# A change to a kernel

A Trainium2 kernel in raw Bass. Each change is traced through the code before it is run; then its result is given, and at the end why.

## The inputs

From the reference program:

~~~python
D_MODEL = 1024
BATCH = 1
SEQ = 512
DEPTH = 2
N_MIXERS = 4
HEAD_DIM = 64
ROPE_THETA = 500000.0
ROT_DIM = HEAD_DIM // 4
Q_BLOCK = 128
A_HEADS = 16
A_KV_HEADS = 4
A_WINDOW = 128
B_HEADS = 16
B_Q_RANK = 384
B_KV_RANK = 256
B_NOPE = 64
B_ROPE = 32
B_V = 64
C_HEADS = 16
C_KV_HEADS = 4
C_CMP_LEN = 32
C_CMP_STRIDE = 16
C_CMP_HIDDEN = 128
C_SEL_LEN = 64
C_N_SEL = 16
C_WINDOW = 512
D_HEADS = 8
D_SUB = 64
M_GROUPS = 4
M_PER_GROUP = 8
M_EXPERTS = M_GROUPS * M_PER_GROUP
M_TOPK = 2
M_HIDDEN = 512
LN_EPS = 1e-5
RMS_EPS = 1e-6
D_MIX = D_MODEL
N_GROUPS = 4
GROUP_WIDTH = D_MIX // N_GROUPS
N_HEADS_GROUP = GROUP_WIDTH // HEAD_DIM
CONF_KERNEL = 31
SHORT_KERNEL = 3
FFN_KERNEL = 3
D_FF = 2816
BLOCK_Q = 128
RET_CHUNK = 128
ROPE_BASE = 10000.0
NORM_EPS = 1e-6
N_IN_SLICES = 12
D_IN = N_IN_SLICES * GROUP_WIDTH
_drawn_inputs = setup_inputs
def setup_inputs(seed=0):
    out = dict(first_inputs(seed))
    for name, value in second_inputs(seed + 1).items():
        if name != "x":
            out[name + "_2"] = value
    return out
def setup_inputs(seed=0):
    import zlib
    import numpy as np
    out = dict(_drawn_inputs(seed))
    spreads = {}
    factors = {'b_q_norm': 7.01, 'b_kv_norm': 3.987, 'conf_dw_b_2': 2.848, 'conf_ln_b_2': 5.999}
    for name, (base, spread) in spreads.items():
        noise = np.random.default_rng([zlib.crc32(name.encode()), seed]).standard_normal(out[name].shape)
        drawn = base * np.exp(spread * noise) if base else spread * noise
        out[name] = jnp.asarray(drawn.astype(out[name].dtype))
    for name, factor in factors.items():
        out[name] = (out[name] * factor).astype(out[name].dtype)
    return out
~~~

## The kernel

This version passes the check below. Parts that the changes do not touch are left out, as marked.

~~~python
import math
from contextlib import ExitStack
import numpy as np
import concourse.bass as bass
from concourse import mybir
F32, BF16, I32, U32 = mybir.dt.float32, mybir.dt.bfloat16, mybir.dt.int32, mybir.dt.uint32
F32R = mybir.dt.float32r
ALU = mybir.AluOpType
ACT = mybir.ActivationFunctionType
AX = mybir.AxisListType
P = 128
SEQ = 512
D = 1024
NT = SEQ // P
ND = D // P
HD = 64
NEG = -1.0e30
DEPTH = 2
# ... lines 19 to 21 left out
B_HEADS, B_QR, B_KVR, B_NOPE, B_ROPE, B_V = 16, 384, 256, 64, 32, 64
GROUPS, PER_GROUP, TOPK, HIDDEN = 4, 8, 2, 512
EXPERTS = GROUPS * PER_GROUP
# ... lines 25 to 50 left out
C_END = C_MASKS + P
# ... lines 52 to 62 left out
    for st in starts:
# ... lines 64 to 94 left out
class Stage:
    def __init__(self, nc, name):
        self.nc, self.name, self.ctx, self.sem_ctx, self.sems = nc, name, ExitStack(), ExitStack(), []
# ... lines 98 to 105 left out
class Link:
    def __init__(self, eng, sem):
        self.eng, self.sem, self.n = eng, sem, 0
# ... lines 109 to 117 left out
class Core:
    def __init__(self, nc, a, out):
        self.nc, self.a, self.out, self.stale = nc, a, out, []
        self.resid = nc.alloc_sbuf_tensor("resid", [P, NT, D], F32)
        self.cst = nc.alloc_sbuf_tensor("cst", [P, C_END], F32)
        self.identb = nc.alloc_sbuf_tensor("identb", [P, P], BF16)
        self.maskab = nc.alloc_sbuf_tensor("maskab", [P, 2 * P], BF16)
# ... lines 125 to 131 stand in the diff
        for st in self.stale:
            for s in st.sems:
                eng.sem_clear(s)
    @property
    def early(self):
        return self.hT[:, :, :].rearrange("p (n a) s -> p n (a s)", n=2)
    def free_stale(self):
# ... lines 139 to 147 stand in the diff
    def ident(self):
        return self.const(C_ID)
def rope_tile(k, dve, link, raw, rot, tables, tmp, rotated):
# ... lines 151 to 153 left out
class Split:
    def __init__(self, st, name, shape):
        self.hi, self.lo = st.sb(name + "_hi", shape, F32R), st.sb(name + "_lo", shape, F32R)
# ... lines 157 to 160 left out
class Plan:
    def __init__(self, k, name, at):
        self.nc, self.name, self.at = k.nc, name, at
    def put(self, name, kb, shape, dt=F32):
        end = int(kb * 1024) + math.prod(shape[1:]) * (2 if dt == BF16 else 4)
        assert int(kb * 1024) % 32 == 0 and self.at + end <= self.nc.sbuf_usable_end, (name, self.at + end)
        return self.nc.alloc_sbuf_tensor_at(f"{self.name}_{name}", shape, dt, offset=self.at + int(kb * 1024))
    def split(self, name, hi_kb, lo_kb, shape):
        return self.put(name + "_hi", hi_kb, shape, F32R), self.put(name + "_lo", lo_kb, shape, F32R)
    def row(self, kb, tensors):
        out, at = [], int(kb * 1024)
# ... lines 172 to 175 left out
class Routing:
    def __init__(self, st, plan, hT, in_blk_kb, in_slot_kb, le_kb, xs_kb, first_kb, then_kb):
        self.hT = hT
# ... lines 179 to 184 left out
        self.ys = plan.put("ys", le_kb - 2, [P, 2, 512], F32R)
        self.sel, self.iota = plan.put("sel", first_kb, [P, SEQ], F32R), plan.put("iota", first_kb + 2, [P, SEQ])
# ... lines 187 to 342 left out
class AfterMix:
    def __init__(self, st, plan, name, gain_kb, small_kb):
        self.gain, self.shift = plan.put(name + "gain", gain_kb, [P, D]), plan.put(name + "shift", gain_kb + 4, [P, D])
        self.gains_at = 32
        self.stats, self.mv, self.lnv, self.rs, self.eps = plan.row(small_kb, [
            (name + n, shape, F32) for n, shape in (("stats", [P, NT, 2, 6]), ("mv", [P, NT, 2]), ("lnv", [P, NT]), ("rs", [P, NT]), ("eps", [P, 1]))])
        (self.gain_in, self.out_made, self.evacuated, self.counted, self.var_ready, self.logged, self.rooted, self.gained, self.normed) = (
            st.sem(name + n) for n in ("gain_in", "out_made", "evacuated", "counted", "var_ready", "logged", "rooted", "gained", "normed_x"))
# ... lines 351 to 353 left out
    def add(self, k, dve, t, half, bank):
        n = 2 * t + half
        part = k.resid[:, t, half * 512:(half + 1) * 512]
        dve.wait_ge(self.out_made, n + 1)
        dve.scalar_tensor_tensor(part, part, ALPHA, k.ps[:, bank, :], ALU.mult, ALU.add).then_inc(self.evacuated, 1)
        dve.wait_ge(self.evacuated, n + 1)
        dve.bn_stats(self.stats[:, t, half, :], part).then_inc(self.counted, 1)
# ... lines 361 to 371 stand in the diff
        act.wait_ge(self.logged, t + 1)
        act.activation(self.rs[:, t:t + 1], self.lnv[:, t:t + 1], ACT.Exp, scale=-0.5).then_inc(self.rooted, 1)
    def norm(self, k, dve, t):
        self.centre(k, dve, t)
        self.finish(k, dve, t)
    def centre(self, k, dve, t):
        if t == 0:
            dve.wait_ge(self.gain_in, self.gains_at)
        dve.wait_ge(self.var_ready, t + 1)
        dve.scalar_tensor_tensor(k.resid[:, t, :], k.resid[:, t, :], self.mv[:, t, 0:1], self.gain[:, :], ALU.subtract, ALU.mult).then_inc(self.gained, 1)
    def finish(self, k, dve, t):
        x = k.resid[:, t, :]
        dve.wait_ge(self.rooted, t + 1)
        dve.wait_ge(self.gained, t + 1)
        dve.scalar_tensor_tensor(x, x, self.rs[:, t:t + 1], self.shift[:, :], ALU.mult, ALU.add).then_inc(self.normed, 1)
    def turn(self, k, pe, rt, t):
        pe.wait_ge(self.normed, t + 1)
        if t:
            pe.wait_ge(rt.taken[0], t)
            pe.wait_ge(rt.taken[1], t)
        for j in range(ND):
            ins = pe.transpose(k.ps[:, 4 + j // 4, (j % 4) * P:(j % 4 + 1) * P], k.resid[:, t, j * P:(j + 1) * P], k.ident)
# ... lines 394 to 414 stand in the diff
WIN_UNITS = [(0, 0, 0), (1, 0, 0), (0, 0, 1), (1, 0, 1), (0, 1, 0), (1, 1, 0), (0, 1, 1), (1, 1, 1),
             (2, 0, 0), (2, 0, 1), (2, 1, 0), (2, 1, 1), (3, 0, 0), (3, 0, 1), (3, 1, 0), (3, 1, 1)]
WIN_DONE = [max(u for u, (n, _, _) in enumerate(WIN_UNITS) if n == t) + 1 for t in range(NT)]
def window_layer(k, base, layer, r, weights):
    st = Stage(k.nc, "win")
    plan = Plan(k, "win", base)
# ... lines 421 to 423 left out
    raw = plan.put("raw", 80, [P, 2, 2048])
    o = [plan.split(f"o{t}", 96 + 8 * t, 100 + 8 * t, [P, ND, P]) for t in range(NT)]
    qT, kT, v = plan.put("q", 128, [P, ND, SEQ]), plan.put("k", 144, [P, 2, SEQ]), plan.put("v", 148, [P, NT, GW])
# ... lines 427 to 433 stand in the diff
        "ident_in", "cst_in", "tab_in", "sink_in", "cast", "x_turned", "x_hi", "x_lo", "hi_made", "lo_made", "proj", "v_kept", "bare_kept",
        "rotated", "placed", "scored", "maxed", "expd", "normed", "turned", "turned_kept", "mixed", "o_hi", "o_lo", "cleared", "half_hi", "half_lo", "chain", "upper_used"))
    x_in, loaded = [st.sem(f"x{t}") for t in range(NT)], [st.sem(f"loaded{n}") for n in range(2)]
    a = k.a
    K, V, Q, O = 0, 1, 2, 6
# ... lines 439 to 444 left out
    cols = lambda t: slice(t * P, (t + 1) * P)
# ... lines 446 to 452 left out
    with k.nc.Block(no_gpsimd_drain=True) as block:
        @block.sync
        def _(sp):
            def load(p):
# ... lines 457 to 462 left out
                elif p < O:
                    gp, half = (p - Q) // 2, (p - Q) % 2
                    for g in range(2):
                        at = HD * (8 * gp + 4 * g + 2 * half)
                        sp.dma_start(dst.rearrange("p (g j c) -> p g j c", g=2, j=ND)[:, g],
                                     a["a_w_in"][0, :, at:at + 2 * HD].rearrange("(j p) c -> p j c", p=P)).then_inc(loaded[p % 2], 16)
                else:
                    gp, half = (p - O) // 2, (p - O) % 2
                    for g in range(2):
                        row = HD * (8 * gp + 4 * g + 2 * half)
# ... lines 473 to 708 left out
            def high(p):
                free = {3: 2, 4: 6, 5: 8, 6: 10, 7: 12, 8: 14, 9: 14}
                if p in free:
                    act.wait_ge(proj, free[p])
                act.wait_ge(loaded[p % 2], loads_of(p))
                act.activation(laid(p, pieces[p][0][:, :]), as_read(p), ACT.Copy).then_inc(hi_made, 1)
# ... lines 715 to 816 left out
            def split_low(t):
                dve.wait_ge(x_hi, t + 1)
                dve.tensor_tensor(x[1][:, :, cols(t)], by_column(t), x[0][:, :, cols(t)].bitcast(F32), ALU.subtract).then_inc(x_lo, 1)
# ... lines 820 to 946 left out
    def __init__(self, nc, name):
        self.slots = nc.alloc_sbuf_tensor(f"{name}_slots", [P, 2, COLS], F32)
        self.weight, self.token = self.slots[:, 0, :], self.slots[:, 1, :]
        self.take = nc.alloc_sbuf_tensor(f"{name}_take", [P, COLS], I32)
        self.expert = nc.alloc_sbuf_tensor(f"{name}_expert", [1, COLS], I32)
        self.blocks = nc.alloc_sbuf_tensor(f"{name}_blocks", [1, 1], I32)
        self.early_in = nc.alloc_semaphore(f"{name}_early_in")
        self.rows_in = nc.alloc_semaphore(f"{name}_rows_in")
        self.x_dram = nc.dram_tensor(f"{name}_x", (SEQ, D), F32, kind="Internal").ap()
        self.half_rows = self.x_dram.rearrange("s (h d) -> (s h) d", h=2)
class ExpertWeights:
    def __init__(self, k, st):
        self.k = k
        more = st.sb("weights", [P, WEIGHT_SETS - 1, 6, 2048])
        sets = [k.ring[:, :, :]] + [more[:, s] for s in range(WEIGHT_SETS - 1)]
        self.gate_up = [[w[:, 2 * m:2 * m + 2, :].rearrange("p s (j c) -> p (s j) c", c=HIDDEN) for m in range(2)] for w in sets]
        self.down = [w[:, 4:6, :].rearrange("p s (j c) -> p (s j) c", c=D) for w in sets]
        self.loaded = [[st.sem(f"loaded{s}_{c}") for c in range(6)] for s in range(WEIGHT_SETS)]
        self.ahead = [st.sem(f"ahead{c}") for c in range(2)]
        self.used = [[st.sem(f"used{s}_{c}") for c in range(6)] for s in range(WEIGHT_SETS)]
    def load(self, sp, layer, s, e, before, chunks=range(6)):
# ... lines 968 to 989 left out
def for_each_block(eng, n, body, turns_done=0):
# ... lines 991 to 995 left out
    with eng.Fori(0, n) as q:
        body(LAST_SET, q + TURNS, q + (EXPERTS - 1))
def experts(k, layer, r, rt, weights, early, held, cl):
    st = Stage(k.nc, f"moe{layer}")
# ... lines 1000 to 1006 stand in the diff
         "tick_sp", "tick_pool", "tick_pe", "chain", "expert_set", "grown", "first_hi"))
# ... lines 1008 to 1010 left out
    loaded, used = weights.loaded, weights.used
    count = dict(min_val=1, max_val=MAX_BLOCKS - EXPERTS + 1)
    TURN, GATE, DOWN, UP_BANK = 0, 1, 2, 3
    gate_out = lambda rows: k.ps[rows, GATE, 256:512]
    turned = k.ps[:, TURN:GATE + 1, 0:256]
# ... lines 1016 to 1018 left out
    with k.nc.Block(no_gpsimd_drain=True) as block:
        @block.sync
        def _(sp):
# ... lines 1022 to 1064 left out
        def _(pe):
# ... lines 1066 to 1085 left out
            def gate_up(s, times, c, ahead):
                out, piece = (gate_out, up_out)[c // 2], piece_in(s, times, c, ahead)
                for i in range(4):
                    j = 4 * (c % 2) + i
# ... lines 1090 to 1096 stand in the diff
                    wait_then_tick(pe, parts_made, 3 * b + 4, tick_pe)
# ... lines 1098 to 1104 stand in the diff
                    gate_up(s, times, c, ahead)
                    if c == 1 and later(b):
                        combine(b - 1, 0)
# ... lines 1108 to 1126 left out
            for s in range(WEIGHT_SETS):
                body(s, 0, s)
# ... lines 1129 to 1136 stand in the diff
            act.preload_act_table_set("silu_and_others")
            k.clear_stale(act)
            def body(s, times, b):
                act.wait_ge(used[s][1], times + 1)
                act.activation(silu[:, :], gate_out(every), ACT.Silu).then_inc(silued, 1)
                act.wait_ge(used[s][5], times + 1)
                for h in range(2):
# ... lines 1144 to 1153 stand in the diff
            link = Link(dve, chain)
            dve.sem_inc(parts_made, 1)
            dve.wait_ge(rows_turned, 1)
            dve.tensor_copy(xsT[:, :, :].rearrange("p (c i) s -> p c (i s)", c=2), turned).then_inc(xsT_kept, 1)
# ... lines 1158 to 1163 left out
            def add(b, t):
                row = k.resid[:, t, :].rearrange("p (h c) -> p h c", h=2)
                dve.wait_ge(combined, 4 * b + t + 1)
                dve.tensor_tensor(row, row, sums(t), ALU.add).then_inc(added, 1)
            def body(s, times, b):
# ... lines 1169 to 1183 left out
                dve.tensor_scalar(sel[:, :], iota[:, :], slot[:, 1, :], None, ALU.is_equal).then_inc(parts_made, 1)
                for h in range(2):
                    high, low = slice(64 * h, 64 * h + 64), slice(64 - 64 * h, P - 64 * h)
                    dve.wait_ge(ys_kept, 2 * b + h + 1)
                    dve.tensor_tensor(ys[low, h, :], k.ps[high, DOWN, :], ys[high, h, :].bitcast(F32), ALU.subtract).then_inc(parts_made, 1)
            for s in range(WEIGHT_SETS):
# ... lines 1190 to 1196 stand in the diff
DOWN_CUTS = (0, 256, 512, B_QR + B_KVR + B_ROPE)
def down_piece(k, p):
    return k.a["b_w_down"][0, :, DOWN_CUTS[p]:DOWN_CUTS[p + 1]].rearrange("(j p) c -> p j c", p=P), ND
LAT_UNITS = [(n, g) for n in range(NT) for g in range(4)]
def latent_layer(k, base, layer, cl, r, weights):
    st = Stage(k.nc, "lat")
    plan = Plan(k, "lat", base)
    x = plan.split("x", 0, 16, [P, ND, SEQ])
    downs = cl.split + [plan.split("d2", 64, 69, [P, 1280])]
    raw = plan.put("raw", 80, [P, 2, 2048])
# ... lines 1207 to 1215 left out
    outs = [plan.split(f"w_o{c}", 16 + 16 * c, 24 + 16 * c, [P, 2048]) for c in range(4)]
    sq, rstd = plan.put("sq", 176, [P, SEQ]), plan.put("rstd", 142, [P, SEQ])
    hT = plan.put("hT", 96, [P, ND, SEQ])
# ... lines 1219 to 1225 stand in the diff
        st.sem(n) for n in (
            "tab_in", "small_in", "fresh", "cleared", "hi_made", "lo_made", "x_turned", "x_hi", "x_lo", "down", "c_kept", "squared", "summed",
            "logged", "rooted", "scaled", "c_hi", "c_lo", "up", "bare_kept", "rotated", "placed", "kr_made", "q_kept", "k_kept", "v_kept", "scored",
            "maxed", "expd", "normed", "turned", "turned_kept", "mixed", "o_hi", "o_lo", "chain", "upper_used"))
    loaded = [st.sem(f"loaded{n}") for n in range(2)]
    a = k.a
    DOWN, UQ, UKV, O = 0, 3, 6, 8
# ... lines 1233 to 1241 left out
    cols = lambda t: slice(t * P, (t + 1) * P)
    units = LAT_UNITS
    scale = (B_NOPE + B_ROPE) ** -0.5
# ... lines 1245 to 1258 left out
    split = lambda p: UQ <= p < O
    def done_of(p):
        return sum(2 if split(n) else 1 for n in range(p + 1))
# ... lines 1262 to 1269 left out
    with k.nc.Block(no_gpsimd_drain=True) as block:
        @block.sync
        def _(sp):
            def load(p):
# ... lines 1274 to 1286 left out
                sp.dma_start(dst, src).then_inc(loaded[p % 2], 16)
            def keep_rows(t):
                sp.wait_ge(am.normed, t + 1)
                sp.dma_start(r.x_dram[t * P:(t + 1) * P, :], k.resid[:, t, :]).then_inc(rt.x_out, 16)
            with k.nc.allow_non_contiguous_dma(reason="640 gains, one to a partition"):
                sp.dma_start(gains[:, 0:3], a["b_q_norm"][0].rearrange("(j p) -> p j", p=P)).then_inc(small_in, 16)
# ... lines 1293 to 1298 stand in the diff
            for p in range(4, O + 4):
                load(p)
# ... lines 1301 to 1303 left out
            sp.wait_ge(lo_made, done_of(O + 3))
# ... lines 1305 to 1322 left out
        def _(pool):
# ... lines 1324 to 1332 left out
        def _(pe):
# ... lines 1334 to 1338 left out
            def down_tile(m, part):
                p = m // 2
                pe.wait_ge(lo_made, done_of(p))
                hi, lo = [y[:, 0:size(p)].rearrange("p (j c) -> p j c", j=ND) for y in downs[p]]
                at = m * P - cuts[p]
                for j in range(ND):
                    ins = split_matmul(pe, k.ps[0:down_rows(m), m, part], [y[:, j, at:at + down_rows(m)] for y in (hi, lo)], [y[:, j, part] for y in x],
                                       j == 0, j == ND - 1)
                return ins
# ... lines 1348 to 1399 left out
            def turn(u, second):
                n, g = units[u]
                done = turns_to(u) + second
                pe.wait_ge(normed, u + 1)
                if done:
                    pe.wait_ge(turned_kept, done)
                for kt in range(2 * second, min(2 * second + 2, n + 1)):
                    for i in range(4):
                        ins = pe.transpose(k.ps[:, 4 + kt % 2, i * P:(i + 1) * P], probs[:, i, cols(kt)], k.ident)
                ins.then_inc(turned, 1)
            def mix(u):
# ... lines 1411 to 1415 left out
                for pair in range(2):
                    for kt in range(n + 1):
                        for half in range(2):
                            i = 2 * pair + half
                            at = B_V * (4 * g + i)
# ... lines 1421 to 1423 left out
            def out_part(t, e):
# ... lines 1425 to 1434 left out
                for j in range(2 * quarter, 2 * quarter + 2):
                    if t == 0 and half == 0 and j % 2 == 0:
                        pe.wait_ge(lo_made, done_of(O + j // 2))
# ... lines 1438 to 1440 left out
                    ins.then_inc(am.out_made, 1)
# ... lines 1442 to 1454 stand in the diff
            for m in range(6):
                down_tile(m, second if m < 4 else slice(0, SEQ)).then_inc(down, 1)
# ... lines 1457 to 1507 left out
        def _(act):
# ... lines 1509 to 1511 left out
            def high(p):
                if p in (UQ, UQ + 1):
                    act.wait_ge(lo_made, done_of(1))
                elif p == UKV:
                    act.wait_ge(down, 6)
                elif p in (O, O + 1):
                    act.wait_ge(kr_made, 4)
# ... lines 1519 to 1525 stand in the diff
                        act.activation(dst, one, ACT.Copy).then_inc(hi_made, 1)
                else:
                    act.activation(whole(p, 0), src, ACT.Copy).then_inc(hi_made, 1)
            def keep_down(m):
                n = down_rows(m)
                act.wait_ge(down, m + 1)
                act.activation(c_raw[0:n, m, :], k.ps[0:n, m, :], ACT.Copy).then_inc(c_kept, 1)
# ... lines 1533 to 1536 left out
            def root(lat):
                act.wait_ge(summed, (3, 5)[lat])
                if lat:
                    act.wait_ge(scaled, 3)
                act.activation(rstd[:, :], k.ps[:, 6 + lat, :], ACT.Ln, scale=1.0 / (B_QR, B_KVR)[lat], bias=rms_eps[:, 0:1]).then_inc(logged, 1)
                act.wait_ge(logged, lat + 1)
                act.activation(rstd[:, :], rstd[:, :], ACT.Exp, scale=-0.5).then_inc(rooted, 1)
# ... lines 1544 to 1569 left out
            def keep_turned(u):
                n = units[u][0]
                for second in range(2 if n >= 2 else 1):
                    nk = min(2, n + 1 - 2 * second)
                    act.wait_ge(turned, turns_to(u) + second + 1)
                    if u and not second:
                        act.wait_ge(mixed, u)
                    act.activation(probsT[:, 2 * second:2 * second + nk, :], k.ps[:, 4:4 + nk, :], ACT.Copy).then_inc(turned_kept, 1)
            def out_high(u):
                n, g = units[u]
                act.wait_ge(mixed, u + 1)
# ... lines 1581 to 1597 stand in the diff
            keep_down(1)
# ... lines 1599 to 1647 left out
            rt.exps(act)
# ... lines 1649 to 1658 stand in the diff
            def low(p):
                dve.wait_ge(hi_made, done_of(p))
                src = source(p)
                if split(p):
                    for lo, hi, one in zip(stores(p, 1), stores(p, 0), parts(p, src)):
                        dve.tensor_tensor(lo, one, hi.bitcast(F32), ALU.subtract).then_inc(lo_made, 1)
# ... lines 1665 to 1670 left out
            def latent_low(m):
                hi, lo = [(y[:, m, :] if m < 3 else None) for y in c_q] if m < 3 else [y[:, m - 3, :] for y in c_kv]
# ... lines 1673 to 1694 left out
            def norms(u):
# ... lines 1696 to 1700 left out
                ins.then_inc(normed, 1)
            def out_low(u):
                n, g = units[u]
# ... lines 1704 to 1726 stand in the diff
            low(4)
# ... lines 1728 to 1772 left out
GATE, CONV, SBQ, SBK, SBV, RQ, RK, RV, RG, SCC, SCH, SCB = range(N_SLICES)
# ... lines 1774 to 1781 left out
TRI_AT = (0, 512, 896, 1152)
TRI = 1280
CHUNKS, CHUNK_WIDE = ((0,), (1,), (2, 3)), (512, 384, 384)
# ... lines 1785 to 1787 left out
    def __init__(self, st, name, mix, norm):
        self.mix, self.norm = mix, norm
        self.squared, self.rooted, self.added = (st.sem(f"{name}_{n}") for n in ("squared", "rooted", "added"))
        if norm:
            self.scaled, self.turned, self.h_hi, self.h_lo = (st.sem(f"{name}_{n}") for n in ("scaled", "turned", "h_hi", "h_lo"))
        self.step = mix + norm
# ... lines 1794 to 1807 left out
def second_block(k, cl):
    st = Stage(k.nc, "l")
    raw = st.sb("raw", [P, 2, 2048])
    par, eps, ln_eps = st.sb("par", [P, DEPTH, 3, P]), st.sb("eps", [P, 1]), st.sb("ln_eps", [P, 1])
    ss, sd, rs = (st.sb(n, [P, 5, 2, NT]) for n in ("ss", "sd", "rs"))
    h, w = Split(st, "h", [P, ND, SEQ]), Split(st, "w", [P, 2, 2048])
    plan = Plan(k, "l", k.nc.sbuf_base)
# ... lines 1815 to 1831 left out
    first = cl.split
# ... lines 1833 to 1844 left out
    cm = AfterMix(st, plan, "c", 0, 84)
# ... lines 1846 to 1852 left out
    views = lambda n, j: [x.rearrange("p (j c) -> p j c", j=j) for x in ring[n]]
    loaded, hi_made, lo_made = [st.sem(f"loaded{n}") for n in range(2)], st.sem("hi_made"), st.sem("lo_made")
    rows_in, par_turned, par_kept, first_gain, end_gain_in, chain, stored, cleared, later_summed, fresh = (
        st.sem(n) for n in ("rows_in", "par_turned", "par_kept", "first_gain", "end_gain_in", "chain", "stored", "cleared", "later_summed", "fresh"))
    last_half, half_squared, half_mean, by_gain = (st.sem(n) for n in ("last_half", "half_squared", "half_mean", "by_gain"))
    opening = Rounds(st, "open", False, True)
    used_before = [s for stage in k.stale for s in stage.sems]
    k.free_stale()
    sig = [Signals(st, l) for l in range(DEPTH)]
# ... lines 1862 to 1864 left out
    index_of = lambda g: order_of_rounds.index(g)
    before_layer = lambda l: ending[l - 1] if l else opening
# ... lines 1867 to 1872 left out
    unit_bank = lambda u: u if u < 8 else u % 2
    up_bank = lambda i, q: 4 * (i % 2) + q
    xn_of = lambda g: out_xn if g in outer else end_xn
# ... lines 1876 to 1884 left out
    with k.nc.Block() as block:
# ... lines 1886 to 1956 left out
        def _(pe):
            def turn(g, t):
                pe.wait_ge(g.scaled, t + 1)
                for j in range(ND):
                    ins = pe.transpose(k.ps[:, 2 * t + j // 4, (j % 4) * P:(j % 4 + 1) * P], xn_of(g)[t % 2][:, j * P:(j + 1) * P], k.ident)
                ins.then_inc(g.turned, 1)
            def ready(l, n):
                pe.wait_ge(lo_made, PIECES * l + n + 1)
            def unit(l, u, cols=slice(0, SEQ)):
# ... lines 1966 to 1975 left out
            def up_unit(l, i, q, cols):
                whi, wlo = views(AT_UP + 2 * i + q // 2, ND)
                m = q % 2
                for j in range(ND):
                    ins = split_matmul(pe, k.ps[:, up_bank(i, q), cols], [x[:, j, m * P:(m + 1) * P] for x in (whi, wlo)],
                                       (h.hi[:, j, cols], h.lo[:, j, cols]), j == 0, j == ND - 1)
# ... lines 1982 to 1988 stand in the diff
                    for t in turns[q]:
                        turn(g, t)
                pe.wait_ge(g.h_lo, NT)
                for q in range(4):
                    one(q, slice(2 * P, SEQ)).then_inc(made, 1)
            def mixer(l):
# ... lines 1995 to 2004 left out
                def pair_scores(tile, c, keys, queries, masked, made):
                    for kt in CHUNKS[c]:
                        at = TRI_AT[kt] - TRI_AT[CHUNKS[c][0]]
# ... lines 2008 to 2223 left out
            def turn_parameters():
                pe.wait_ge(rows_in, DEPTH * 11 * 16)
                for l in range(DEPTH):
# ... lines 2227 to 2232 stand in the diff
            for l in range(DEPTH):
                in_halves(l, before_layer(l), lambda q, cols: unit(l, q, cols), 0, sig[l].proj, *([((), (2,), (3,), ())] if l == 0 else []))
                if l == 0:
                    turn_parameters()
                mixer(l)
                project_out(l)
                feed_forward(l)
        @block.scalar
        def _(act):
            def high(l, n):
# ... lines 2243 to 2264 left out
                elif n >= 4:
                    act.wait_ge(x.proj, DONE[n - 2])
                elif n >= 2:
                    if l:
                        act.wait_ge(sig[l - 1].down_made, NT)
# ... lines 2270 to 2284 stand in the diff
                    act.activation(junk[:, :], tile_banks(t), ACT.Square, accum_out=ss[:, r, 0, t:t + 1]).then_inc(g.squared, 1)
                    root(g, 0, t)
                if g.norm:
                    act.wait_ge(g.added if g.mix else cm.normed, t + 1)
                    act.activation(junk[:, :], k.resid[:, t, :], ACT.Square, accum_out=ss[:, r, g.mix, t:t + 1]).then_inc(g.squared, 1)
# ... lines 2290 to 2442 left out
            def feed_forward(l):
                x = sig[l]
                for i in range(STEPS):
# ... lines 2446 to 2458 left out
                    for m in range(2):
                        act.wait_ge(x.product, 2 * i + m + 1)
                        act.activation(act_t[0][:, 2 * i + m, :], conv_of(m), ACT.Copy).then_inc(x.act_hi, 1)
                for d in range(2, STEPS):
                    high(l, AT_DOWN + d)
            def keep_parameters():
                for l in range(DEPTH):
                    act.wait_ge(par_turned, l + 1)
                    for s in range(3):
# ... lines 2468 to 2488 stand in the diff
                x = sig[l]
# ... lines 2490 to 2499 left out
        def _(dve):
            link = Link(dve, chain)
            def low(l, n):
                m = PIECES * l + n
                hi, lo = ring[n]
# ... lines 2505 to 2510 left out
            def finish(g, t):
# ... lines 2512 to 2520 left out
            def split_low(g, t):
                dve.wait_ge(g.h_hi, t + 1)
                dve.tensor_tensor(tile_cols(h.lo, t), by_column(t), tile_cols(h.hi, t).bitcast(F32), ALU.subtract).then_inc(g.h_lo, 1)
# ... lines 2524 to 2674 left out
            def feed_forward(l):
                x = sig[l]
                for i in range(STEPS):
# ... lines 2678 to 2690 left out
                    for m in range(2):
                        dve.wait_ge(x.act_hi, 2 * i + m + 1)
# ... lines 2693 to 2728 stand in the diff
                mixer(l)
                low(l, AT_UP)
                low(l, AT_UP + 1)
                dve.wait_ge(sig[l].gains_in, 32)
                finish_all(outer[l], lambda n: None)
                feed_forward(l)
                dve.wait_ge(end_gain_in, 32 if l + 1 < DEPTH else 16 * (2 * DEPTH - 1))
# ... lines 2736 to 2741 left out
def program(nc, a, out):
# ... lines 2743 to 2745 left out
    first = Stage(nc, "first")
# ... lines 2747 to 2754 stand in the diff
    def held_second(sp):
        weights.load(sp, 1, 1, 1, lambda c: None, range(5, 6))
        weights.load_ahead(sp, 1)
    rt = window_layer(k, base, 0, routes[0], weights)
    experts(k, 0, routes[0], rt, weights, lambda n: down_piece(k, n), held_first, openings[0])
    rt = latent_layer(k, base, 1, openings[0], routes[1], weights)
# ... lines 2761 to 2780 left out
~~~

## The check

Each version is built for the chip and then run in the instruction-level simulator with its race detector on. The run must end, and the outputs must be finite and agree with the reference within bounds. A version can fail by a data race, a semaphore race, a deadlock, NaN or inf, wrong values, a read of memory that it has not written, or a refusal by the build. The simulator fills memory that was never written with NaN and refuses most reads of bytes that still belong to an earlier tile.

## Change 1, to the kernel above

~~~diff
--- before.py
+++ after.py
@@ -125,7 +125,8 @@
         self.masksb = nc.alloc_sbuf_tensor("masksb", [P, P], BF16)
         self.rankb = nc.alloc_sbuf_tensor("rankb", [P, 2, P], BF16)
         self.ps = nc.alloc_psum_tensor("ps", [P, 8, 512], F32)
-        self.gain_in, self.summed, self.added = (nc.alloc_semaphore(n) for n in ("gain_in", "summed", "added"))
+        self.moments = nc.alloc_sbuf_tensor("moments", [P, 3, NT], F32)
+        self.gain_in, self.summed, self.added, self.meaned, self.squared = (nc.alloc_semaphore(n) for n in ("gain_in", "summed", "added", "meaned", "squared"))
     def attention_buffers(self, st):
         self.hT, self.ring = st.sb("hT", [P, ND, SEQ]), st.sb("ring", [P, 6, 2048])
     def clear_stale(self, eng):
@@ -139,9 +140,9 @@
         for st in self.stale:
             st.sem_ctx.close()
         self.stale = []
-    def run_on(self, pe, n):
+    def run_on(self, pe, n, bank=6):
         for _ in range(n):
-            pe.matmul(self.ps[:, 6, :], self.ident, self.cst[:, 0:512], start=True, stop=True)
+            pe.matmul(self.ps[:, bank, :], self.ident, self.cst[:, 0:512], start=True, stop=True)
     def const(self, at, n=P):
         return self.cst[:, at:at + n]
     @property
@@ -361,11 +362,6 @@
         if half:
             dve.wait_ge(self.counted, n + 1)
             dve.bn_aggr(self.mv[:, t, :], self.stats[:, t, :, :]).then_inc(self.var_ready, 1)
-    def stats_of_rows(self, k, dve, t):
-        for half in range(2):
-            dve.bn_stats(self.stats[:, t, half, :], k.resid[:, t, half * 512:(half + 1) * 512]).then_inc(self.counted, 1)
-        dve.wait_ge(self.counted, 2 * t + 2)
-        dve.bn_aggr(self.mv[:, t, :], self.stats[:, t, :, :]).then_inc(self.var_ready, 1)
     def root(self, act, t):
         act.wait_ge(self.var_ready, t + 1)
         act.activation(self.lnv[:, t:t + 1], self.mv[:, t, 1:2], ACT.Ln, bias=self.eps[:, 0:1]).then_inc(self.logged, 1)
@@ -394,21 +390,49 @@
             if j % 4 == 3:
                 ins.then_inc(rt.turned, 1)
 class Opening:
-    def __init__(self, k, plan, norm, gain_kb, raw, split_kb):
-        self.norm, self.plan, self.raw = norm, plan, raw
+    def __init__(self, k, plan, norm, table, gain_kb, raw, junk, split_kb):
+        self.norm, self.plan, self.table, self.raw, self.junk = norm, plan, table, raw, junk
         self.gain, self.shift = plan.put("gain", gain_kb, [P, D]), plan.put("shift", gain_kb + 4, [P, D])
         self.split = [plan.split(f"first{n}", hi, lo, [P, 2048]) for n, (hi, lo) in enumerate(split_kb)]
-        self.gain_in, self.summed, self.added = k.gain_in, k.summed, k.added
+        self.gain_in, self.summed, self.added, self.meaned, self.squared = k.gain_in, k.summed, k.added, k.meaned, k.squared
     def load_gains(self, k, sp):
         for vector, name in ((self.gain, "ln_g"), (self.shift, "ln_b")):
             sp.dma_start(vector[:, :], k.a[name][self.norm, 1:2, :].to_broadcast([P, D])).then_inc(self.gain_in, 16)
     def lend(self, norm):
         norm.gain, norm.shift, norm.gain_in, norm.gains_at = self.gain, self.shift, self.gain_in, 32 * (self.norm + 1)
+    def times(self, t):
+        return NT * self.norm + t + 1
+    def last_tiles(self, k, pe):
+        pe.wait_ge(self.added, self.times(1))
+        for t in range(2, NT):
+            for h in range(2):
+                ins = pe.matmul(k.ps[:, 2 * t + h, :], self.sel[:, t * P:(t + 1) * P], self.ys[:, h, :], start=True, stop=True)
+            ins.then_inc(self.summed, 1)
     def add(self, k, dve, t):
-        n, row = 2 * self.norm + t - 1, k.resid[:, t, :].rearrange("p (h c) -> p h c", h=2)
-        dve.wait_ge(self.summed, n)
-        dve.tensor_tensor(row, row, k.ps[:, 2 * t:2 * t + 2, :], ALU.add).then_inc(self.added, 1)
-        dve.wait_ge(self.added, n)
+        row = k.resid[:, t, :].rearrange("p (h c) -> p h c", h=2)
+        bank = 2 * t if t >= 2 else 4 + 2 * t
+        if t >= 2:
+            dve.wait_ge(self.summed, 2 * self.norm + t - 1)
+        dve.scalar_tensor_tensor(row, row, 1.0, k.ps[:, bank:bank + 2, :], ALU.mult, ALU.add, accum_out=k.moments[:, 0, t:t + 1]).then_inc(self.added, 1)
+        dve.wait_ge(self.added, self.times(t))
+        dve.tensor_scalar(k.moments[:, 1, t:t + 1], k.moments[:, 0, t:t + 1], -1.0 / D, None, ALU.mult).then_inc(self.meaned, 1)
+    def square(self, k, act, t):
+        act.wait_ge(self.meaned, self.times(t))
+        if self.times(t) > 1:
+            act.wait_ge(self.squared, self.times(t) - 1)
+        act.activation(self.junk[:, :], k.resid[:, t, :], ACT.Square, bias=k.moments[:, 1, t:t + 1], accum_out=k.moments[:, 2, t:t + 1]).then_inc(self.squared, 1)
+    def deviation(self, k, act, norm, t, func, eps):
+        act.wait_ge(self.squared, self.times(t))
+        act.activation(norm.lnv[:, t:t + 1], k.moments[:, 2, t:t + 1], func, scale=1.0 / D, bias=eps[:, 0:1]).then_inc(norm.logged, 1)
+    def root(self, k, act, norm, t):
+        self.deviation(k, act, norm, t, ACT.Ln, norm.eps)
+        act.wait_ge(norm.logged, t + 1)
+        act.activation(norm.rs[:, t:t + 1], norm.lnv[:, t:t + 1], ACT.Exp, scale=-0.5).then_inc(norm.rooted, 1)
+    def centre(self, k, dve, norm, t):
+        if t == 0:
+            dve.wait_ge(norm.gain_in, norm.gains_at)
+        dve.wait_ge(self.meaned, self.times(t))
+        dve.scalar_tensor_tensor(k.resid[:, t, :], k.resid[:, t, :], k.moments[:, 1, t:t + 1], self.gain[:, :], ALU.add, ALU.mult).then_inc(norm.gained, 1)
 def take_turned(k, copy, eng, rt, t, half):
     eng.wait_ge(rt.turned, 2 * t + half + 1)
     copy(rt.hT[:, 4 * half:4 * half + 4, t * P:(t + 1) * P], k.ps[:, 4 + half, :].rearrange("p (j c) -> p j c", j=4)).then_inc(rt.taken[half], 1)
@@ -427,7 +451,7 @@
     probs, probsT = plan.put("probs", 152, [P, 2, 4, 2 * P]), plan.put("probsT", 160, [P, 2, 4 * P])
     bare, tmp, tables = plan.put("bare", 164, [P, 2, SEQ]), plan.put("tmp", 168, [P, 2, SEQ]), plan.put("tables", 172, [P, 2, SEQ])
     am = AfterMix(st, plan, "m", 164, 181)
-    rt = Routing(st, plan, k.hT, 160, 164, 172, 168, 178.25, 174.375)
+    rt = Routing(st, plan, k.hT, 160, 164, 172, 168, 178.125, 174.375)
     sinks, mx, nm, sm, es, rd = plan.row(181.5, [("sinks", [P, A_HEADS], F32)] + [(n, [P, 2, 4], F32) for n in ("mx", "nm", "sm", "es", "rd")])
     (ident_in, cst_in, tab_in, sink_in, cast, x_turned, x_hi, x_lo, hi_made, lo_made, proj, v_kept, bare_kept, rotated, placed, scored, maxed,
      expd, normed, turned, turned_kept, mixed, o_hi, o_lo, cleared, half_hi, half_lo, chain, upper_used) = (st.sem(n) for n in (
@@ -1000,7 +1024,7 @@
     xs, xsT = rt.xs, st.sb("xsT", [P, ND, SLOTS])
     silu, hid, hidT = st.sb("silu", [P, 256]), st.sb("hid", [P, 256]), st.sb("hidT", [P, 2, P])
     take, slot = st.sb("take", [P, 1], I32), st.sb("slot", [P, 2, 1])
-    ys, sel, iota = rt.ys, rt.sel, rt.iota
+    ys, sel, iota = cl.ys, cl.sel, _ = rt.ys, rt.sel, rt.iota
     (take_set, slot_set, rows_turned, xsT_kept, silued, hid_kept, hid_turned, hidT_kept, ys_kept, parts_made, combined, added, tick_sp, tick_pool, tick_pe, chain,
      expert_set, grown, first_hi) = (st.sem(n) for n in (
          "take_set", "slot_set", "rows_turned", "xsT_kept", "silued", "hid_kept", "hid_turned", "hidT_kept", "ys_kept", "parts_made", "combined", "added",
@@ -1090,7 +1114,7 @@
                     for h in range(2):
                         ins = pe.matmul(out(slice(64 * h, 64 * h + 64)), xsT[:, j, :], piece[:, i, 256 * h:256 * h + 256], start=j == 0, stop=j == ND - 1)
                 ins.then_inc(used[s][c], 1)
-            def combine(b, second, last=False):
+            def combine(b, second):
                 if second or later(b):
                     wait_then_tick(pe, added, 4 * b + 2 * second, tick_pe)
                 if not second:
@@ -1098,7 +1122,7 @@
                 for t in (2 * second, 2 * second + 1):
                     for h in range(2):
                         ins = pe.matmul(sums(t)[:, h, :], sel[:, t * P:(t + 1) * P], ys[:, h, :], start=True, stop=True)
-                    ins.then_inc(cl.summed if last and second else combined, 1)
+                    ins.then_inc(combined, 1)
             def body(s, times, b, ahead=False):
                 wait_then_tick(pe, xsT_kept, b + 1, tick_pe)
                 for c in range(4):
@@ -1129,8 +1153,7 @@
             for s in range(WEIGHT_SETS):
                 body(s, 1, WEIGHT_SETS + s, ahead=s == 0)
             for_each_block(pe, n, body, 2)
-            for second in range(2):
-                combine(n + (EXPERTS - 2), second, last=True)
+            combine(n + (EXPERTS - 2), 0)
         @block.scalar
         def _(act):
             n = act.value_load(r.blocks[0:1, 0:1], **count)
@@ -1144,10 +1167,12 @@
                     rows_ = slice(64 * h, 64 * h + 64)
                     act.activation(ys[rows_, h, :], k.ps[rows_, DOWN, :], ACT.Copy).then_inc(ys_kept, 1)
             for_each_block(act, n, body)
+            act.preload_act_table_set(cl.table)
             act.wait_ge(r.early_in, 32)
-            for m in range(2):
-                act.activation(cl.split[m][0][:, :], cl.raw[:, m, :], ACT.Copy).then_inc(first_hi, 1)
-            act.wait_ge(first_hi, 2)
+            act.activation(cl.split[0][0][:, :], cl.raw[:, 0, :], ACT.Copy).then_inc(first_hi, 1)
+            for t in range(2):
+                cl.square(k, act, t)
+            act.wait_ge(first_hi, 1)
         @block.vector
         def _(dve):
             n = dve.value_load(r.blocks[0:1, 0:1], **count)
@@ -1190,7 +1215,8 @@
                 body(s, 0, s)
             for_each_block(dve, n, body, 1)
             for t in range(2):
-                add(n + (EXPERTS - 2), t)
+                dve.wait_ge(combined, 4 * n + 4 * (EXPERTS - 2) + t + 1)
+                cl.add(k, dve, t)
     k.free_stale()
     st.retire(k)
 SECOND_AT = 83 * 1024 + 544
@@ -1219,7 +1245,7 @@
     cm = AfterMix(st, plan, "c", 170, 180.75)
     am = AfterMix(st, plan, "m", 170, 181.25)
     cl.lend(cm)
-    rt = Routing(st, plan, hT, 160, 164, 172, 168, 178.25, 174.375)
+    rt = Routing(st, plan, hT, 160, 164, 172, 168, 178.125, 174.375)
     gains, nm, sm, rd, rms_eps = plan.row(180.25, [("gains", [P, 5], F32), ("nm", [P, 4], F32), ("sm", [P, 4], F32), ("rd", [P, 4], F32), ("rms_eps", [P, 1], F32)])
     (tab_in, small_in, fresh, cleared, hi_made, lo_made, x_turned, x_hi, x_lo, down, c_kept, squared, summed, logged, rooted, scaled, c_hi, c_lo,
      up, bare_kept, rotated, placed, kr_made, q_kept, k_kept, v_kept, scored, maxed, expd, normed, turned, turned_kept, mixed, o_hi, o_lo, chain, upper_used) = (
@@ -1293,6 +1319,7 @@
                 sp.dma_start(gains[:, 3:5], a["b_kv_norm"][0].rearrange("(j p) -> p j", p=P)).then_inc(small_in, 16)
             load(2)
             load(3)
+            sp.wait_ge(cl.summed, 2)
             rt.load_router(k, sp, layer)
             sp.wait_ge(down, 2)
             sp.dma_start(tables[:, :, :], a["k_ropeb"]).then_inc(tab_in, 16)
@@ -1442,13 +1469,21 @@
                 elif (t, e) == (3, 3):
                     ins.then_inc(upper_used, 1)
             first, second = slice(0, 2 * P), slice(2 * P, SEQ)
+            cl.last_tiles(k, pe)
+            k.run_on(pe, 4, bank=0)
             turn_x(0)
             turn_x(1)
             pe.wait_ge(x_lo, 2)
-            down_tile(0, first)
+            for low in range(2):
+                if low:
+                    pe.wait_ge(lo_made, done_of(0))
+                for m in range(2):
+                    weights_of = [y[:, :].rearrange("p (j c) -> p j c", j=ND) for y in downs[0]][low][:, :, m * P:(m + 1) * P]
+                    for j in range(ND):
+                        for y in x[:1] if low else x:
+                            pe.matmul(k.ps[:, m, first], weights_of[:, j, :], y[:, j, first], start=not low and j == 0 and y is x[0], stop=low == 1 and j == ND - 1)
+            down_tile(2, first)
             turn_x(2)
-            down_tile(1, first)
-            down_tile(2, first)
             turn_x(3)
             down_tile(3, first)
             pe.wait_ge(x_lo, NT)
@@ -1519,7 +1554,8 @@
                     act.wait_ge(up, UP[("qn", 7)] + 1)
                 elif p >= O + 2:
                     act.wait_ge(up, len(kinds))
-                act.wait_ge(loaded[p % 2], 16 * (p // 2))
+                if p >= 2:
+                    act.wait_ge(loaded[p % 2], 16 * (p // 2))
                 src = source(p)
                 if split(p):
                     for dst, one in zip(stores(p, 0), parts(p, src)):
@@ -1581,17 +1617,19 @@
                 if n >= 2:
                     act.wait_ge(am.out_made, 2 * (n - 1))
                 act.activation(o[0][:, 2 * g:2 * g + 2, cols(n % 2)], k.ps[:, 6, 0:2 * P].rearrange("p (i q) -> p i q", i=2), ACT.Copy).then_inc(o_hi, 1)
-            act.sem_inc(hi_made, 2)
-            act.preload_act_table_set("natural_log_exp_and_others")
+            act.sem_inc(hi_made, 1)
             act.wait_ge(cleared, 3)
-            cm.root(act, 0)
-            cm.root(act, 1)
+            cl.root(k, act, cm, 0)
+            cl.root(k, act, cm, 1)
             split_high(0)
             split_high(1)
+            high(1)
+            cl.square(k, act, 2)
+            cl.root(k, act, cm, 2)
             high(2)
-            cm.root(act, 2)
+            cl.square(k, act, 3)
+            cl.root(k, act, cm, 3)
             split_high(2)
-            cm.root(act, 3)
             split_high(3)
             high(3)
             keep_down(0)
@@ -1649,10 +1687,6 @@
         @block.vector
         def _(dve):
             link = Link(dve, chain)
-            def stats(t):
-                if t >= 2:
-                    cl.add(k, dve, t)
-                cm.stats_of_rows(k, dve, t)
             def split_low(t):
                 dve.wait_ge(x_hi, t + 1)
                 dve.tensor_tensor(x[1][:, :, cols(t)], by_column(t), x[0][:, :, cols(t)].bitcast(F32), ALU.subtract).then_inc(x_lo, 1)
@@ -1704,23 +1738,21 @@
                 dve.wait_ge(o_hi, u + 1)
                 at = o[1][:, 2 * g:2 * g + 2, cols(n % 2)], o[0][:, 2 * g:2 * g + 2, cols(n % 2)].bitcast(F32)
                 dve.tensor_tensor(at[0], k.ps[:, 6, 0:2 * P].rearrange("p (i q) -> p i q", i=2), at[1], ALU.subtract).then_inc(o_lo, 1)
-            stats(0)
-            cm.centre(k, dve, 0)
+            cl.centre(k, dve, cm, 0)
+            cl.centre(k, dve, cm, 1)
             cm.finish(k, dve, 0)
-            stats(1)
-            cm.centre(k, dve, 1)
             cm.finish(k, dve, 1)
             split_low(0)
+            split_low(1)
             low(0)
-            split_low(1)
+            cl.add(k, dve, 2)
             low(1)
-            stats(2)
-            cm.centre(k, dve, 2)
+            cl.centre(k, dve, cm, 2)
+            cl.add(k, dve, 3)
             cm.finish(k, dve, 2)
-            stats(3)
-            cm.centre(k, dve, 3)
+            cl.centre(k, dve, cm, 3)
+            cm.finish(k, dve, 3)
             split_low(2)
-            cm.finish(k, dve, 3)
             split_low(3)
             low(2)
             low(3)
@@ -1982,7 +2014,17 @@
                 return ins
             def in_halves(l, g, one, piece, made, turns=((), (), (3,), ())):
                 pe.wait_ge(g.h_lo, 2)
-                for q in range(4):
+                if g is opening:
+                    for low in range(2):
+                        if low:
+                            ready(l, 0)
+                        for q in range(2):
+                            weights_of = views(0, ND)[low][:, :, q * P:(q + 1) * P]
+                            for j in range(ND):
+                                for y in (h.hi,) if low else (h.hi, h.lo):
+                                    pe.matmul(k.ps[:, unit_bank(q), 0:2 * P], weights_of[:, j, :], y[:, j, 0:2 * P],
+                                              start=not low and j == 0 and y is h.hi, stop=low == 1 and j == ND - 1)
+                for q in range(2 if g is opening else 0, 4):
                     if q % 2 == 0:
                         ready(l, piece + q // 2)
                     one(q, slice(0, 2 * P))
@@ -2227,6 +2269,8 @@
                     for s in range(3):
                         ins = pe.transpose(k.ps[:, 6 + l, s * P:s * P + n_par[s]], rows[0:n_par[s], l, s, :], k.cst[0:n_par[s], C_ID:C_ID + n_par[s]])
                     ins.then_inc(par_turned, 1)
+            cl.last_tiles(k, pe)
+            k.run_on(pe, 4, bank=0)
             turn(opening, 0)
             turn(opening, 1)
             pe.wait_ge(fresh, 1)
@@ -2270,15 +2314,16 @@
                 elif l:
                     act.wait_ge(sig[l - 1].down_used, 4 + 2 * n)
                 m = PIECES * l + n
-                act.wait_ge(loaded[m % 2], 16 * (m // 2))
+                if m >= 2:
+                    act.wait_ge(loaded[m % 2], 16 * (m // 2))
                 act.activation(ring[n][0], piece(m), ACT.Copy).then_inc(hi_made, 1)
             def root(g, n, t):
                 r, v = index_of(g), g.step * t + n + 1
                 act.wait_ge(g.squared, v)
                 act.activation(sd[:, r, n, t:t + 1], ss[:, r, n, t:t + 1], ACT.Sqrt, scale=1.0 / D, bias=eps[:, 0:1]).then_inc(g.rooted, 1)
             def finish(g, t, made):
-                junk, r = xn_of(g)[t % 2], index_of(g)
-                if t >= 2:
+                junk, r = cl.junk if g is opening else xn_of(g)[t % 2], index_of(g)
+                if t >= 2 and g is not opening:
                     act.wait_ge(g.turned if g.norm else g.added, t - 1)
                 if g.mix:
                     act.wait_ge(made, t + 1)
@@ -2468,21 +2513,23 @@
                         ins = act.activation(par[:, l, s, 0:n_par[s]], k.ps[:, 6 + l, s * P:s * P + n_par[s]], ACT.Copy)
                     ins.then_inc(par_kept, 1)
             def deviation(t):
-                act.wait_ge(cm.var_ready, t + 1)
-                act.activation(cm.lnv[:, t:t + 1], cm.mv[:, t, 1:2], ACT.Sqrt, bias=ln_eps[:, 0:1]).then_inc(cm.logged, 1)
-            act.sem_inc(hi_made, 2)
+                cl.deviation(k, act, cm, t, ACT.Sqrt, ln_eps)
+            act.sem_inc(hi_made, 1)
             act.wait_ge(cleared, 2)
             deviation(0)
+            deviation(1)
             finish(opening, 0, None)
-            deviation(1)
             finish(opening, 1, None)
             split_high(opening, 0)
             split_high(opening, 1)
+            high(0, 1)
+            cl.square(k, act, 2)
             deviation(2)
+            cl.square(k, act, 3)
+            deviation(3)
             finish(opening, 2, None)
-            deviation(3)
+            finish(opening, 3, None)
             split_high(opening, 2)
-            finish(opening, 3, None)
             split_high(opening, 3)
             act.wait_ge(fresh, 1)
             for l in range(DEPTH):
@@ -2693,36 +2740,34 @@
                         dve.tensor_tensor(act_t[1][:, 2 * i + m, :], conv_of(m), act_t[0][:, 2 * i + m, :].bitcast(F32), ALU.subtract).then_inc(x.act_lo, 1)
                 for d in range(2, STEPS):
                     low(l, AT_DOWN + d)
-            def stats(t):
-                if t >= 2:
-                    cl.add(k, dve, t)
-                cm.stats_of_rows(k, dve, t)
             def centre(t):
-                cm.centre(k, dve, t)
+                cl.centre(k, dve, cm, t)
             def normed(t):
                 dve.wait_ge(cm.logged, t + 1)
                 dve.reciprocal(cm.rs[:, t:t + 1], cm.lnv[:, t:t + 1]).then_inc(cm.rooted, 1)
                 cm.finish(k, dve, t)
-            for t in range(2):
-                stats(t)
-                centre(t)
-                normed(t)
+            centre(0)
+            centre(1)
+            normed(0)
+            normed(1)
             dve.wait_ge(first_gain, 16)
+            dve.wait_ge(cl.summed, 2 * DEPTH)
             finish(opening, 0)
             finish(opening, 1)
             split_low(opening, 0)
+            split_low(opening, 1)
             low(0, 0)
-            split_low(opening, 1)
+            cl.add(k, dve, 2)
             low(0, 1)
-            stats(2)
             centre(2)
+            cl.add(k, dve, 3)
             normed(2)
-            stats(3)
-            finish(opening, 2)
             centre(3)
             normed(3)
+            for t in range(2, NT):
+                dve.wait_ge(opening.turned, t - 1)
+                finish(opening, t)
             split_low(opening, 2)
-            finish(opening, 3)
             split_low(opening, 3)
             dve.wait_ge(fresh, 1)
             for l in range(DEPTH):
@@ -2747,8 +2792,9 @@
     k.attention_buffers(first)
     weights = ExpertWeights(k, first)
     at = [Plan(k, "open0", base), Plan(k, "open1", base + SECOND_AT)]
-    openings = [Opening(k, at[0], 0, 144, at[0].put("raw", 112, [P, 2, 2048]), ((32, 40), (48, 56))),
-                Opening(k, at[1], 1, 36, k.early, ((8, 52), (16, 60)))]
+    junk = at[0].put("junk", 165.5, [P, D], BF16)
+    openings = [Opening(k, at[0], 0, "natural_log_exp_and_others", 144, at[0].put("raw", 112, [P, 2, 2048]), junk, ((32, 40), (48, 56))),
+                Opening(k, at[1], 1, "sqrt_and_others", 36, k.early, junk, ((8, 52), (16, 60)))]
     def held_first(sp):
         weights.load(sp, 0, 2, 2, lambda c: None, range(1, 2))
         weights.load_ahead(sp, 0)
~~~

### Trace

1. Hunks in order.
- Core: adds `moments` [P,3,NT] F32 (48 bytes a partition) and semaphores `meaned`, `squared`.
- `run_on`: gains a bank argument, default 6.
- AfterMix: `stats_of_rows` removed.
- Opening: takes `table` and `junk`; new `times`, `last_tiles`, `square`, `deviation`, `root`, `centre`, and a rewritten `add`.
- Window and latent: `Routing` first_kb goes from 178.25 to 178.125.
- Experts: `cl.ys`, `cl.sel` kept. The PE tail does only half 0 of the last combine; ACT makes one split piece and squares tiles 0 and 1; DVE calls `cl.add`.
- Latent: SP waits `cl.summed`; PE runs `last_tiles`, warm-up matmuls and a reordered first two down tiles; ACT and DVE openings are rewritten.
- Second block: `in_halves` has a special start for `opening`; PE, ACT and DVE openings are rewritten.
- Program: `junk` BF16 [P,D] at 165.5 KB of open0.

2. Space. `junk` starts at 165.5*1024 = 169472, a multiple of 32, and takes 2048 bytes, ending at 167.5 KB. `sel` starts at 182400, also a multiple of 32. `iota` ends at 186496 where it used to end at 186624. That frees 128 bytes, against 48 for `moments` (64 if padded to 32), so the top of the plan does not rise. What the row at 174.375 KB occupies is left out.

3. `junk` against the second block. The stage's visible buffers sum to 16 + 3 + 32 + 32 KB plus 544 bytes, which equals `SECOND_AT`. If the stage starts at `base`, `cm`'s small row at 84 KB lands at about 167.53 KB, just past `junk`. That closes on the printed sizes.

4. Experts tail. Does DVE wait for the right combine? `4 * n + 4 * (EXPERTS - 2) + t + 1` is 4*(n+30)+t+1, the value the old `add(b, t)` used with b = n+30. The bank is `4 + 2 * t`: 4 and 6 for t = 0, 1. The definition of `sums` is left out. Before the change, tiles 2 and 3 from `combine` were read at banks 4 and 6, which fits a sums area of banks 4 to 7. `combine(..., 0)` produces exactly two `combined` increments, and both are awaited.

5. Counts for norm 0. `added` reaches 2 in experts; `last_tiles` waits `times(1)` = 2 and so overwrites banks 4 to 7 only after both adds have read them. `summed` goes 1, 2; `add(2)` waits 1 and `add(3)` waits 2. For norm 1, `times(1)` = 6 and the `summed` waits are 3 and 4. These agree.

6. Legality of the add. `scalar_tensor_tensor` has one SBUF tensor and one PSUM tensor input, within the limit of one PSUM tensor input that the Trainium skill's PSUM page gives for VectorE. The accumulator output is F32. `square` writes BF16 `junk` in SBUF and accumulates into F32 `moments`; the bias is a [P,1] SBUF operand. Each `moments` column is written before it is read: column 0 is ordered by `added`, column 1 by `meaned`, column 2 by `squared`.

7. `hi_made` in latent. `act.sem_inc(hi_made, 1)` stands for piece 0, finished in experts under `act.wait_ge(first_hi, 1)`; `high(1)` makes 2. `low(0)` needs `done_of(0)` = 1 and `low(1)` needs 2. `high(1)` skips the `loaded` wait, but `r.early_in` was awaited at 32 in experts. This closes.

8. `resid` in latent, tiles 0 and 1. `square` reads these rows in the experts block, and ACT's later `cl.root` waits `squared`. `centre(0)` and `centre(1)` write them in the next block. Whether the end of a block orders the two is in the builder; the printed code gives this pair no other wait.

9. `resid` in latent, tiles 2 and 3. Here both sides are in one block.
ACT: `high(1)`, `cl.square(k, act, 2)`, `cl.root(k, act, cm, 2)`, `high(2)`, `cl.square(k, act, 3)`.
DVE: `cl.add(k, dve, 2)`, `low(1)`, `cl.centre(k, dve, cm, 2)`, `cl.add(k, dve, 3)`, `cm.finish(k, dve, 2)`, `cl.centre(k, dve, cm, 3)`.
`square(2)` reads `k.resid[:, t, :]` after `meaned` >= 3. `centre(2)` writes `k.resid[:, t, :]` in place with (x - mean) * gain, and its only wait for t = 2 is `dve.wait_ge(self.meaned, self.times(t))`, again 3. Does anything make DVE wait for the square? `low(1)` waits `hi_made` >= 2, which comes from `high(1)`, ahead of the square. No DVE line waits `squared`. The first DVE wait that implies the square is in `finish(2)`, `rooted` >= 3, after the write has been issued. So the ACT read and the DVE write are unordered.

10. Tile 3 confirms it with less slack. `finish(2)` waits `rooted` >= 3, raised by `root(2)`, which ACT issues before `high(2)` and `square(3)`. DVE then does one 1024-column operation and starts `centre(3)` on `meaned` >= 4, already met by its own `add(3)`. ACT must get through all of `high(2)`, including its `loaded` wait, before `square(3)` even starts. The row can be centred and scaled before or while it is squared. In the old code `bn_stats` and `centre` sat on one engine with `var_ready` between them; the removed `dve.wait_ge(self.var_ready, t + 1)` covered this, and `meaned` does not replace it.

11. Second block, same pair. DVE runs `low(0, 1)`, `centre(2)`; ACT runs `high(0, 1)`, `cl.square(k, act, 2)`. The same missing order recurs for tiles 2 and 3.

12. Second block, turns. The call passes `((), (2,), (3,), ())`, and the body turns `turns[q]`. For `opening` the loop is now `range(2, 4)`, so `turns[1]` = (2,) is never visited. Before the loop PE turns only tiles 0 and 1; inside it, only tile 3. `opening.turned` ends at 3 of 4, and banks 4 and 5 hold `last_tiles` sums instead of the transposed tile 2. PE then waits `g.h_lo` >= `NT`. The wait in `split_high` is left out; if it asks for t + 1, tile 3 never passes and the block hangs, otherwise tile 2 is wrong. This lies a whole layer after step 9.

13. Other places, briefly. `run_on(pe, 4, bank=0)` reads constants, and the later start=True on bank 0 overwrites its result. `junk` writes are ordered on ACT by `squared` or by `root`'s wait. The split low/high matmul order opens bank m once, `start` true only for the first matmul.

14. Weighing. Step 9 is met first: the latent layer runs before the second block, and the missing order holds on every schedule, since no semaphore links `square(2)` or `square(3)` to the following `centre`. Step 12 is a likely hang, reached later. The forecast is that the race detector stops the run on `resid` in the latent layer, ACT's squaring read against DVE's in-place centring write.

Verdict before the run: it fails with a data race (chance of passing: 3 in 100).

### Result

The version failed with a data race.

~~~text
RaceCondition: Single-core race (core 0)
READ(resid) without proper synchronization with prior op WRITE(resid) which is DVE instruction #684, but this READ is only synchronized with DVE instructions through #682.
Prior Instruction I-6513 : DVE TensorScalarPtr wait:S[meaned]>=3 out=[dt.float32@resid_set+2048:[[4096, 128], [1, 1024]]] in=[dt.float32@resid_set+2048:[[4096, 128], [1, 1024]], dt.float32@moments_set+6:[[12, 128], [1, 1]], dt.float32@open0_gain_51_set:[[1024, 128], [1, 1024]]] op0=AluOpType.add reverse0=False op1=AluOpType.mult reverse1=False apply_transpose=False is_tensor_scalar_addr=False is_scalar_tensor_tensor=True is_tensor_tensor_scan=False negate_second_output=False  update:S[lat_cgained]++1
Current Instruction I-6105 : ACT Activation wait:S[squared]>=2 out=[dt.bfloat16@open0_junk_49_set:[[1024, 128], [1, 1024]], dt.float32@moments_set+10:[[12, 128], [1, 1]]] in=[dt.float32@resid_set+2048:[[4096, 128], [1, 1024]], dt.float32@moments_set+6:[[12, 128], [1, 1]], 1, 0] func=ActivationFunctionType.Square  update:S[squared]++1
~~~

## Trying a fix

Step 9: DVE #684, I-6513, centres tile 2 (`resid_set+2048`) on `meaned` >= 3; ACT I-6105, squaring that tile on `squared` >= 2, is covered only through #682. Opening's `centre` must wait for `squared`, which mends both layers. Step 12's lost turn of tile 2 is mended too.

~~~diff
--- before.py
+++ after.py
@@ -433,4 +433,5 @@
             dve.wait_ge(norm.gain_in, norm.gains_at)
         dve.wait_ge(self.meaned, self.times(t))
+        dve.wait_ge(self.squared, self.times(t))
         dve.scalar_tensor_tensor(k.resid[:, t, :], k.resid[:, t, :], k.moments[:, 1, t:t + 1], self.gain[:, :], ALU.add, ALU.mult).then_inc(norm.gained, 1)
 def take_turned(k, copy, eng, rt, t, half):
@@ -2276,5 +2277,5 @@
             pe.wait_ge(fresh, 1)
             for l in range(DEPTH):
-                in_halves(l, before_layer(l), lambda q, cols: unit(l, q, cols), 0, sig[l].proj, *([((), (2,), (3,), ())] if l == 0 else []))
+                in_halves(l, before_layer(l), lambda q, cols: unit(l, q, cols), 0, sig[l].proj, *([((), (), (2, 3), ())] if l == 0 else []))
                 if l == 0:
                     turn_parameters()
~~~

Each `square` increments `squared` only after its read, so the in-place write now follows it. No cycle appears: `square(2)` and `square(3)` need only the preceding `add` and the ACT work printed before them. PE turns tiles 2 and 3 once `scaled` reaches 3 and 4, after both adds have read banks 4 to 7, so `turned` reaches 4. The remaining risk is `junk` or the longer-lived `ys` and `sel` overlapping a buffer on a left-out line; a pass is more likely than not. Chance of passing: 77 in 100.

The patched version passed the check.

The pass confirms that both hunks together clear the check; neither was run alone, and the patched version was not run on a chip. The patch cures the race: the `squared` wait gives up the overlap of a tile's square with its centring and holds the DVE instructions queued behind that centring, and it makes the kept `meaned` wait redundant. Tile 2 is now turned after unit 2's first half. The `junk`, `ys` and `sel` worry leaned on left-out lines; the check showed no fault there.

## Why change 1 failed

Engines run in parallel and are ordered only by semaphores, as the Trainium skill's architecture page states. A value that both engines wait for does not order one engine's read before the other's in-place write. Before the change, `bn_stats` and the centring were both on DVE, with `counted` and `var_ready` waits between.

On a chip the square could therefore read centred and scaled rows, giving a wrong variance; not run.

For the second fault, all four tiles must be transposed before `h_lo` can reach `NT`, so a loop that skips `turns[1]` needs that turn made elsewhere.

The trace in hindsight. The forecast was right, by the right cause. Step 10 has one slip: "the removed `dve.wait_ge(self.var_ready, t + 1)`". That line still stands in `AfterMix.centre`; the openings merely call `Opening.centre`, which lacks it. Step 8's doubt over tiles 0 and 1 is not settled by the message; the patched version's wait covers those tiles too. Step 12's count of 3 turns out of 4 follows from the printed loop, and the patched version makes the fourth with `(2, 3)` at `q` = 2. Which symptom that fault would give was not run. Steps 4 and 13 (`sums`, the rest of `finish`) leaned partly on left-out lines.

To carry over. When a statistic moves from the engine that later overwrites its input to another engine, check that the in-place write is ordered, directly or through other waits, after that engine's last read, not just after a value both engines consume.
